# A change to a kernel

A Trainium2 kernel in raw Bass. Each change is traced through the code before it is run; then its result is given, and at the end why.

## The inputs

From the reference program:

~~~python
D_MODEL = 1024
BATCH = 1
SEQ = 256
DEPTH = 1
CHUNK = 64
NORM_EPS = 1e-5
SB_HEADS = 8
SB_HEAD_DIM = 64
SB_WIDTH = SB_HEADS * SB_HEAD_DIM
Q_BLOCK = 128
POOL_WINDOWS = (2, 4, 8, 16)
POOL_GROUPS = len(POOL_WINDOWS)
POOL_GROUP_DIM = 128
POOL_WIDTH = POOL_GROUPS * POOL_GROUP_DIM
MIX_WIDTH = SB_WIDTH + POOL_WIDTH
IN_PROJ_WIDTH = 3 * SB_WIDTH + POOL_WIDTH
N_EXPERTS = 32
TOP_K = 4
D_FF = D_MODEL
SWIGLU_LIMIT = 7.0
SWIGLU_ALPHA = 1.702
EXPERT_BLOCK = 256
kernel_name = "stickbreak_pool_hybrid_moe"
_drawn_inputs = setup_inputs
def setup_inputs(seed: int = 0) -> dict:
    key = jax.random.key(seed)
    ks = jax.random.split(key, 17)
    f32 = jnp.float32
    nrm = lambda k, shape, s: jax.random.normal(k, shape, f32) * s
    L = DEPTH
    return {
        "x": jax.random.normal(ks[0], (BATCH, SEQ, D_MODEL), f32),
        "norm1_g": 1.0 + nrm(ks[1], (L, D_MODEL), 0.02),
        "w_in": nrm(ks[2], (L, D_MODEL, IN_PROJ_WIDTH), D_MODEL ** -0.5),
        "sb_norm_g": 1.0 + nrm(ks[3], (L, SB_WIDTH), 0.02),
        "w_pool": nrm(ks[4], (L, POOL_GROUPS, POOL_GROUP_DIM, POOL_GROUP_DIM), POOL_GROUP_DIM ** -0.5),
        "pool_scale": 1.0 + nrm(ks[5], (L, POOL_GROUPS, POOL_GROUP_DIM), 0.02),
        "w_out": nrm(ks[6], (L, MIX_WIDTH, D_MODEL), MIX_WIDTH ** -0.5),
        "norm2_g": 1.0 + nrm(ks[7], (L, D_MODEL), 0.02),
        "w_router": nrm(ks[8], (L, D_MODEL, N_EXPERTS), D_MODEL ** -0.5),
        "b_router": nrm(ks[9], (L, N_EXPERTS), 0.01),
        "w_gate_up": nrm(ks[10], (L, N_EXPERTS, D_MODEL, 2 * D_FF), D_MODEL ** -0.5),
        "b_gate_up": nrm(ks[11], (L, N_EXPERTS, 2 * D_FF), 0.02),
        "w_down": nrm(ks[12], (L, N_EXPERTS, D_FF, D_MODEL), D_FF ** -0.5),
        "b_down": nrm(ks[13], (L, N_EXPERTS, D_MODEL), 0.02),
        "final_norm_g": 1.0 + nrm(ks[14], (D_MODEL,), 0.02),
    }
def setup_inputs(seed=0):
    import zlib
    import numpy as np
    out = dict(_drawn_inputs(seed))
    spreads = {}
    factors = {'b_router': 2.869, 'b_gate_up': 6.653, 'b_down': 7.547, 'final_norm_g': 2.869}
    for name, (base, spread) in spreads.items():
        noise = np.random.default_rng([zlib.crc32(name.encode()), seed]).standard_normal(out[name].shape)
        drawn = base * np.exp(spread * noise) if base else spread * noise
        out[name] = __import__('jax').numpy.asarray(drawn.astype(out[name].dtype))
    for name, factor in factors.items():
        out[name] = (out[name] * factor).astype(out[name].dtype)
    return out
~~~

## The kernel

This version passes the check below. Parts that the changes do not touch are left out, as marked.

~~~python
from contextlib import ExitStack
import concourse.bass as bass
from concourse import mybir
F32 = mybir.dt.float32
I32 = mybir.dt.int32
BF16 = mybir.dt.bfloat16
ALU = mybir.AluOpType
ACT = mybir.ActivationFunctionType
AX_X = mybir.AxisListType.X
P = 128
EPS = 1e-5
TOP_K = 4
# ... lines 13 to 15 left out
SLOTS = 64
SENTINEL = 2.0e38
TAKEN = 3.0e38
def build(nc, x, norm1_g, w_in, sb_norm_g, w_pool, pool_scale, w_out, norm2_g, w_router, b_router,
          w_gate_up, b_gate_up, w_down, b_down, final_norm_g, out):
    _, S, D = x.shape
    NIN = w_in.shape[2]
    _, NE, _, F2 = w_gate_up.shape
    F = F2 // 2
    SBW = sb_norm_g.shape[1]
    _, NG, GC, _ = w_pool.shape
    HD = 64
    TT = S // P
# ... lines 29 to 31 left out
    HALF = 512
# ... lines 33 to 35 left out
    UP_CHUNKS = KD
    DOWN_CHUNKS = KF // 2
    PER_EXPERT = UP_CHUNKS + DOWN_CHUNKS
    BODY = 4
# ... lines 40 to 49 left out
    def slot_of(n, first=False):
# ... lines 51 to 59 left out
    rows = {
# ... lines 61 to 64 left out
    with ExitStack() as ctx:
        def sb(name, shape, dt=F32):
            return ctx.enter_context(nc.sbuf_tensor(name, shape, dt))
        def sem(name):
# ... lines 69 to 75 left out
        xres = sb("xres", [P, TT, D])
# ... lines 77 to 83 left out
        scat_one = [late[:, 3584 + S * r:3584 + S * (r + 1)] for r in range(2)]
        area = sb("area", [P, 10240])
        def part(lo, n, a=None):
            v = area[:, lo:lo + n]
            return v if a is None else v.rearrange("p (a b) -> p a b", a=a)
        hT = part(0, KD * S, KD)
        mixT = [xn[:, 1, S * j:S * (j + 1)] for j in range(4)] + [part(S * j, S) for j in range(4)]
        qkT = part(2048, 2048, 8)
        vtok = part(4096, TT * SBW, TT)
        uT = part(5120, NG * (S + 16), NG)
# ... lines 94 to 96 left out
        sq = part(9824, S)
        h2T = part(0, KD * S, KD)
        xT = part(0, 1024, KD)
        gatec, upc = [part(1024 + HALF * i, HALF) for i in range(2)]
        diag = [gatec[:, tt * P:(tt + 1) * P] for tt in range(TT)]
        g2rows = part(7744, 2 * P)[0:4, :]
        wide = sb("wide", [P, D])
        ypair = wide[:]
        def ylast(r, half):
            c = HALF * (r ^ half)
            return wide[half * SLOTS:(half + 1) * SLOTS, c:c + HALF]
        hidT_all = wide[:].rearrange("p (a b) -> p a b", a=KF)
# ... lines 109 to 111 left out
        def table(lo, n):
            return small[:, TT * lo:TT * (lo + n)].rearrange("p (a b) -> p a b", a=TT)
# ... lines 114 to 117 left out
        bias = sb("bias", [P, HALF])
        row_of, sel = sb("row_of", [P, 2]), sb("sel", [P, P])
        vecs = sb("vecs", [16, P])
        vecT = sb("vecT", [P, 24])
        ident = sb("ident", [P, P])
        masks = sb("masks", [P, 4 * P])
        negtri, negones, before, headmean = [masks[:, P * i:P * (i + 1)] for i in range(4)]
        pick = masks[:, 0:2 * P].rearrange("p (a b) -> p a b", a=TT)
        lparts = [masks[:, P * (2 + tt):P * (3 + tt)] for tt in range(TT)]
        stack = sb("stack", [P, NE])
        ones = sb("ones", [P, P], BF16)
        before_b = sb("before_b", [P, P], BF16)
# ... lines 130 to 136 stand in the diff
        edge = sb("edge", [P, NG, 16])
        gate = sb("gate", [P, TT, NE])
        rank = sb("rank", [P, TT, NE + 2])
        gtab = sb("gtab", [P, TT, NE // 2 + 1, 3])
        stat = sb("stat", [P, 24])
# ... lines 142 to 144 left out
        bank = [acc[:, b // 2, (b % 2) * HALF:(b % 2 + 1) * HALF] for b in range(4)]
        bank += [ctx.enter_context(nc.psum_tensor(f"bank{i}", [P, HALF], F32)) for i in range(4, 8)]
        G1, SBG, PSC = vecT[:, 0:8], vecT[:, 8:12], vecT[:, 12:16]
        G2 = vecT[:, 16:24]
        def d_step(src, k):
            lo = (k // 2) * 2 * P
            return src[:, lo + k % 2:lo + 2 * P:2]
        BG, BU, BY, BM = bank[4], bank[5], bank[6], bank[7]
        x_in = [sem(f"x_in{i}") for i in range(TT)]
        vecs_in = [sem(f"vecs_in{i}") for i in range(4)]
        wpool_in, wrouter_in, brow_in, bdown_in, fg_in = map(
            sem, ("wpool_in", "wrouter_in", "brow_in", "bdown_in", "fg_in"))
        wqk_in = [sem(f"wqk_in{i}") for i in range(8)]
        wv_in = [sem(f"wv_in{i}") for i in range(2)]
        wu_in = [sem(f"wu_in{i}") for i in range(2)]
        wout_in = [sem(f"wout_in{i}") for i in range(4)]
        chunk_in = [sem(f"chunk_in{i}") for i in range(PLACES // 2)]
        pickr_ok, diag_ok, lg_s = map(sem, ("pickr_ok", "diag_ok", "lg_s"))
        bias_in = sem("bias_in")
        chunks_used = sem("chunks_used")
        gain_ok = sem("gain_ok")
        row_c, sel_ok = sem("row_c"), sem("sel_ok")
        out_done = sem("out_done")
        consts, ones_c, pool_c, iota_f, edge_c = map(sem, ("consts", "ones_c", "pool_c", "iota_f", "edge_c"))
        vec_t, vec_c, g1_c = sem("vec_t"), sem("vec_c"), sem("g1_c")
        warm = sem("warm")
        ssq, rtd, rinv, xn_ok = map(sem, ("ssq", "rtd", "rinv", "xn_ok"))
        tr, tr_c, tr_a, wrouter_c = map(sem, ("tr", "tr_c", "tr_a", "wrouter_c"))
        qk_ok, v_ok, u_ok, wo_half = map(sem, ("qk_ok", "v_ok", "u_ok", "wo_half"))
        q_c, k_c, v_c, v2_c, u_c = map(sem, ("q_c", "k_c", "v_c", "v2_c", "u_c"))
        win_add, win_out, mix_ok = map(sem, ("win_add", "win_out", "mix_ok"))
        z_ok, t1, t2, t3, l_add, l_ok, zc_ok, a_exp, a_ok, o_ok, o_c, sq_ok, ms_ok = map(
            sem, ("z_ok", "t1", "t2", "t3", "l_add", "l_ok", "zc_ok", "a_exp", "a_ok", "o_ok", "o_c",
                  "sq_ok", "ms_ok"))
        hs_rt, hs_inv, sbn = map(sem, ("hs_rt", "hs_inv", "sbn"))
        pool_ok, poolT_ok = sem("pool_ok"), sem("poolT_ok")
        wo_ok, x2_ok = sem("wo_ok"), sem("x2_ok")
        lp_ok, lp_c, g0_ok, x0_ok = map(sem, ("lp_ok", "lp_c", "g0_ok", "x0_ok"))
        lg_ok, lg_c, mx, ntop, t8, mr, mask_ok, ex_ok, exm_ok, den, gate_ok = map(
            sem, ("lg_ok", "lg_c", "mx", "ntop", "t8", "mr", "mask_ok", "ex_ok", "exm_ok", "den",
                  "gate_ok"))
        maskb_ok, rank_ok, rank_c, cnt_m, flag_ok, gtab_ok, gT_ok, gT_c, bd_ok = map(
            sem, ("maskb_ok", "rank_ok", "rank_c", "cnt_m", "flag_ok", "gtab_ok", "gT_ok", "gT_c",
                  "bd_ok"))
        pick_ok, info_ok, info_c, scat_ok, ga_ok, gb_ok, xa_ok, xb_ok = map(
            sem, ("pick_ok", "info_ok", "info_c", "scat_ok", "ga_ok", "gb_ok", "xa_ok", "xb_ok"))
        gc_ok, uc_ok, sig_ok, t_ok, h_ok, hT_ok, hT_c, y_lo, y_hi, comb_ok = map(
# ... lines 192 to 199 stand in the diff
            if slot >= RING + 4:
                return late[:]
            if slot >= RING:
                return part((slot - RING + 1) * CHUNK, 2 * CHUNK)
            return ring[:, slot * CHUNK:(slot + 2) * CHUNK]
        def place(slot):
            return pair_place(slot & ~1)[:, (slot % 2) * CHUNK:(slot % 2 + 1) * CHUNK]
        def up_w(slot, gu, half):
            lo = gu * F + half * HALF
            return place(slot)[:, lo:lo + HALF]
        def down_w(slot, s, half):
            lo = s * D + half * HALF
            return place(slot)[:, lo:lo + HALF]
        def head_rms(j):
            return xn[:, 0, S * j:S * (j + 1)]
        block = ctx.enter_context(nc.Block())
        @block.sync
        def _(sp):
            for tt in range(TT):
                sp.dma_start(xres[:, tt, :], x[0, tt * P:(tt + 1) * P, :]).then_inc(x_in[tt], 16)
# ... lines 220 to 222 left out
            for w, col, done in ((w_v, 2 * SBW, wv_in), (w_u, 3 * SBW, wu_in)):
                for c in range(2):
                    sp.dma_start(w[:, 4 * c:4 * c + 4, :],
                                 w_in[0, c * HALF:(c + 1) * HALF, col:col + SBW].rearrange(
                                     "(k p) n -> p k n", p=P)).then_inc(done[c], 16)
# ... lines 228 to 232 left out
            def rows_of(e, c, n):
                if c < UP_CHUNKS:
                    src = rows["wgu"][bass.ds(e * D + (c // 2) * 2 * P, 2 * P), :]
                    return src.rearrange("(p s) f -> p s f", s=2)[:, c % 2:c % 2 + n, :]
                c -= UP_CHUNKS
                src = rows["wd"][bass.ds(e * F + (c // 2) * 4 * P, 4 * P), :]
                return src.rearrange("(p s) f -> p s f", s=4)[:, 2 * (c % 2):2 * (c % 2) + 2 * n, :]
            def load_two(e, c, s):
                src = rows_of(e, c, 2)
                dst = pair_place(s).rearrange("p (s f) -> p s f", s=src.shape[1])
                sp.dma_start(dst, src).then_inc(chunk_in[s // 2], 16)
            def first_expert(e):
                for c in range(0, PER_EXPERT, 2):
# ... lines 246 to 266 left out
                    else:
                        sp.wait_ge(chunks_used, n + 2 - PLACES)
                    load_two(e, c, s)
            def load_expert(e, m0):
                for c in range(0, PER_EXPERT, 2):
                    sp.wait_ge(chunks_used, e * PER_EXPERT + (c + 1) - (RING - 1))
# ... lines 273 to 282 left out
            for r, c, m in LAST_LOADS:
                if m is None:
                    load_two(base // PER_EXPERT + 2 + r, c, RING + c - 4)
                elif m < LAST_SINGLE:
                    sp.wait_ge(chunks_used, base + m + 2 - RING)
                    load_two(base // PER_EXPERT + 2 + r, c, slot_of(m))
                else:
                    for n in range(2):
                        sp.wait_ge(chunks_used, base + m + n + 1 - RING)
                        src = rows_of(NE - 1, c + n, 1)
                        dst = place(slot_of(m) + n).rearrange("p (s f) -> p s f", s=src.shape[1])
                        sp.dma_start(dst, src).then_inc(last_in if n else chunk_in[slot_of(m) // 2], 16)
# ... lines 295 to 297 left out
            sp.dma_start(out[0, P:2 * P, HALF:D], xn[:, 1, HALF:D]).then_inc(out_done, 16)
            sp.wait_ge(out_done, 48)
        @block.gpsimd
        def _(pool):
            g = nc.gpsimd
            g.memset(ident[:], 0.0).then_inc(pool_c, 1)
# ... lines 304 to 306 left out
            g.affine_select(ident[:], ident[:], compare_op=ALU.not_equal, fill=1.0, base=0,
# ... lines 308 to 312 left out
            g.iota(iota[:], pattern=[[1, S]], base=0, channel_multiplier=0,
# ... lines 314 to 325 left out
            for gr in range(NG):
                pool.wait_ge(u_c, gr // 2 + 1)
                src = uT[:, gr, :]
                for lev in range(gr + 1):
# ... lines 330 to 334 left out
                    dst = win[lev % 2]
                    g.tensor_tensor(dst[:, 16:16 + S], src[:, 16:16 + S], src[:, 16 - w:16 - w + S],
                                    ALU.add).then_inc(win_add, 1)
                    n += 1
                    src = dst
        @block.scalar
        def _(act):
            a = nc.scalar
            for i, (src, lo, n) in enumerate(((norm1_g, 0, 8), (sb_norm_g, 8, 4),
                                              (pool_scale, 12, 4))):
                v = src[0, :, :] if len(src.shape) == 3 else src.rearrange("l (r c) -> (l r) c", c=P)
                act.dma_start(vecs[lo:lo + n, :], v).then_inc(vecs_in[i], 16)
# ... lines 347 to 349 left out
            for tt in range(TT):
                act.wait_ge(x_in[tt], 16)
                a.activation(xn[:, tt, :], xres[:, tt, :], ACT.Square,
# ... lines 353 to 361 left out
                                 bank[5 + 2 * tt][:, k * P:(k + 1) * P], ACT.Copy,
                                 scale=G1[:, 4 + k:5 + k]).then_inc(tr_a, 1)
            act.dma_start(wpool[:], w_pool[0].rearrange("g c d -> c g d")).then_inc(wpool_in, 16)
            act.dma_start(wrouter[:].rearrange("p (c s) e -> p c s e", s=2), w_router[0].rearrange(
# ... lines 366 to 372 stand in the diff
            act.wait_ge(qk_ok, 1)
            for b in range(2):
                a.activation(qkT[:, 2 * b:2 * b + 2, :],
                             bank[b][:].rearrange("p (a t) -> p a t", a=2), ACT.Copy,
# ... lines 377 to 402 left out
            def pooled_out(b):
                act.wait_ge(pool_ok, b + 1)
                for g in (2 * b, 2 * b + 1):
                    a.activation(mixT[4 + g], bank[6 + b][:, (g % 2) * S:(g % 2 + 1) * S],
                                 ACT.Copy, scale=PSC[:, g:g + 1]).then_inc(poolT_ok, 1)
            def head_root(j):
                act.wait_ge(ms_ok, j + 1)
                lo = 0 if j >= 2 else S
                a.activation(head_rms(j), bank[4 + j % 2][:, lo:lo + S], ACT.Sqrt,
# ... lines 412 to 449 left out
            def last_gains():
                for c in range(2):
                    act.wait_ge(gain_ok, c + 1)
                    a.activation(fgrow[:, c * HALF:(c + 1) * HALF], (BY, BU)[c][:], ACT.Copy).then_inc(
# ... lines 454 to 457 left out
            def fast_hidden(e, dst=hidT):
                act.wait_ge(hT_ok, e + 1)
                a.activation(dst, BG[:].rearrange("p (j t) -> p j t", j=4), ACT.Copy).then_inc(hT_c, 1)
            def fast_expert(e, r, gains=False):
# ... lines 462 to 465 left out
                act.wait_ge(chunks_used, (e + 1) * PER_EXPERT)
                lo = (r % 2) * SLOTS
                a.activation(ypair[lo:lo + SLOTS, 0:HALF], BY[0:SLOTS, :], ACT.Copy).then_inc(y_lo, 1)
# ... lines 469 to 482 left out
            with act.Else():
# ... lines 484 to 494 left out
                act.wait_ge(chunks_used, NE * PER_EXPERT - DOWN_CHUNKS)
                a.activation(ylast(0, 0), BY[0:SLOTS, :], ACT.Copy).then_inc(y30, 1)
                act.wait_ge(chunks_used, NE * PER_EXPERT)
                a.activation(ylast(1, 0), BM[0:SLOTS, :], ACT.Copy).then_inc(y31, 1)
# ... lines 499 to 511 left out
            act.dma_start(out[0, P:2 * P, 0:HALF], xn[:, 1, 0:HALF]).then_inc(out_done, 16)
        @block.vector
        def _(dve):
            v = nc.vector
            v.memset(ones[:], 1.0).then_inc(ones_c, 1)
# ... lines 517 to 540 left out
            v.tensor_scalar(row_of[64:P, :], row_of[64:P, :], -64.0, None, ALU.add).then_inc(row_c, 1)
# ... lines 542 to 554 left out
            def first_half(tt, k, n):
                dve.wait_ge(tr, 2 * tt + 1)
                v.tensor_tensor(
                    hT[:, k:k + n, tt * P:(tt + 1) * P],
                    bank[4 + 2 * tt][:, k * P:(k + n) * P].rearrange("p (k t) -> p k t", k=n),
                    G1[:, k:k + n].unsqueeze(2).to_broadcast([P, n, P]), ALU.mult).then_inc(g1_c, 1)
# ... lines 561 to 573 left out
            def softplus_head(j):
                t = lw[j % 2]
                dve.wait_ge(t3, j + 1)
                for h in range(2):
                    v.scalar_tensor_tensor(out=t[:, h, :], in0=bank[2 * (j % 2) + h][:, 0:384],
                                           scalar=0.0, in1=t[:, h, :], op0=ALU.max,
                                           op1=ALU.add).then_inc(l_add, 1)
# ... lines 581 to 593 left out
            def heads_out(j):
                dve.wait_ge(o_ok, j + 1)
                v.tensor_copy(mixT[j], bank[4 + j % 2][:, 0:S]).then_inc(o_c, 1)
# ... lines 597 to 610 left out
            v.reduce_sum(stack[:], ident[:].rearrange("p (a e) -> p e a", a=4), AX_X).then_inc(
# ... lines 612 to 639 left out
            def residual(tt, hf):
                dve.wait_ge(wo_ok, 1 if tt == 0 else 2 + hf)
                v.tensor_tensor(xres[:, tt, hf * HALF:(hf + 1) * HALF],
                                xres[:, tt, hf * HALF:(hf + 1) * HALF], bank[2 * tt + hf][:],
                                ALU.add).then_inc(x2_ok, 1)
# ... lines 645 to 662 left out
            def largest(tt):
# ... lines 664 to 666 left out
                v.scalar_tensor_tensor(out=lg[:, tt, 0:NE], in0=bank[tt][:, 2 * P:2 * P + NE],
                                       scalar=stat[:, 6 + tt:7 + tt], in1=brow[:], op0=ALU.mult,
                                       op1=ALU.add).then_inc(lg_c, 1)
# ... lines 670 to 691 left out
            def pick_rows(q, dst=pick):
                v.tensor_tensor(
                    dst.rearrange("p a (r s) -> p a r s", r=2),
                    iota[:, 1:SLOTS + 1].unsqueeze(1).unsqueeze(1).to_broadcast([P, TT, 2, SLOTS]),
                    rank[:, :, bass.ds(2 * q, 2)].unsqueeze(3).to_broadcast([P, TT, 2, SLOTS]),
                    ALU.is_equal).then_inc(pick_ok, 1)
            def scale_rows(q):
                dve.wait_ge(pick_ok, q + 1)
                for tt in range(TT):
                    d = v.tensor_scalar(pick[:, tt, :], pick[:, tt, :], stat[:, 6 + tt:7 + tt], None,
                                        ALU.mult)
                d.then_inc(pickr_ok, 1)
            def pick_scaled(q):
                for tt in range(TT):
                    for r in range(2):
                        d = v.tensor_scalar(pick[:, tt, r * SLOTS:(r + 1) * SLOTS],
# ... lines 708 to 711 left out
            def scatter_matrix(q, p):
                dve.wait_ge(info_ok, q + 1)
                v.tensor_copy(info[:], BM[:, 0:3]).then_inc(info_c, 1)
                dve.wait_ge(info_c, q + 1)
                for r in range(2):
                    lo = r * SLOTS
                    d = v.tensor_scalar(scat[p][lo:lo + SLOTS, :], iota[lo:lo + SLOTS, :],
                                        info[lo:lo + SLOTS, 2:3], info[lo:lo + SLOTS, r:r + 1],
                                        ALU.is_equal, ALU.mult)
                d.then_inc(scat_ok, 1)
            def gathered(q, p, kh, ready, done, src=BM):
                dve.wait_ge(ready, q + 1)
                v.tensor_tensor(xT[:, 4 * kh:4 * kh + 4, :],
                                src[:].rearrange("p (k t) -> p k t", k=4),
                                G2[:, 4 * kh:4 * kh + 4].unsqueeze(2).to_broadcast([P, 4, P]),
                                ALU.mult).then_inc(done, 1)
            dve.wait_ge(rank_ok, 1)
            dve.wait_ge(mask_ok, 1)
            v.scalar_tensor_tensor(out=rank[:, :, 0:NE],
                                   in0=bank[2][:, 0:TT * NE].rearrange("p (a e) -> p a e", a=TT),
                                   scalar=1.0, in1=mask, op0=ALU.add,
# ... lines 733 to 740 left out
            v.tensor_tensor(exm, ex, mask, ALU.mult).then_inc(exm_ok, 1)
            dve.wait_ge(exm_ok, 1)
            v.reduce_sum(stat[:, 12:14], exm, AX_X).then_inc(den, 1)
            dve.wait_ge(den, 1)
# ... lines 745 to 754 stand in the diff
            pick_rows(0, pick0)
            for tt in range(TT):
                v.tensor_scalar(gate[:, tt, :], exm[:, tt, :], stat[:, 14 + tt:15 + tt], None,
                                ALU.mult).then_inc(gate_ok, 1)
            dve.wait_ge(gate_ok, 2)
            dve.wait_ge(pool_c, 5)
            gathered_first(2, bank[0], ga_ok, xa_ok)
# ... lines 762 to 770 stand in the diff
                dve.wait_ge(ready[0], ready[1])
                v.tensor_scalar(gatec, gbank[:], LIMIT, None, ALU.min).then_inc(gc, 1)
                if before_up is not None:
                    dve.wait_ge(before_up[0], before_up[1])
                v.tensor_scalar(upc, ubank[:], LIMIT, -LIMIT, ALU.min, ALU.max).then_inc(uc, 1)
                dve.wait_ge(gc, n)
                dve.wait_ge(uc, n)
                v.scalar_tensor_tensor(out=upc, in0=upc, scalar=1.0, in1=gatec, op0=ALU.add,
                                       op1=ALU.mult).then_inc(tm, 1)
# ... lines 780 to 790 stand in the diff
                lo = (r % 2) * SLOTS
                v.tensor_copy(ypair[lo:lo + SLOTS, HALF:D], BY[SLOTS:P, :]).then_inc(y_hi, 1)
            def clamped(e, used):
                swiglu(e + 1, (chunks_used, used), BG, BU, gc_ok, uc_ok, sig_ok, t_ok, h_ok)
            def pair_before_last():
# ... lines 796 to 803 left out
                d.then_inc(pick_ok, 1)
# ... lines 805 to 809 left out
                v.tensor_copy(info_one, BM[:, 0:8]).then_inc(info_c, 1)
                dve.wait_ge(info_c, q + 2)
# ... lines 812 to 814 left out
                d.then_inc(scat_ok, 1)
# ... lines 816 to 819 left out
                gathered(q + 1, 0, 0, ga_ok, xa_ok)
                gathered(q + 1, 0, 1, gb_ok, xb_ok)
                rows_out(e, 1)
            def last_pair():
                used = (NE - 2) * PER_EXPERT + UP_CHUNKS
                clamped(NE - 2, used)
                choose_bias(NE - 1)
                used += UP_CHUNKS
                clamped(NE - 1, used)
                dve.wait_ge(chunks_used, used + DOWN_CHUNKS)
# ... lines 830 to 839 stand in the diff
                swiglu(2 * q + 2, (chunks_used, q * (2 * PER_EXPERT) + (PER_EXPERT + UP_CHUNKS)), BG, BU, gc_ok, uc_ok, sig_ok, t_ok, h_ok)
# ... lines 841 to 850 stand in the diff
                for tt in range(TT):
                    for dst, lo, n in ((many[0], 0, 4), (many[1], 4, 2), (many[2], 6, 2)):
                        kh, k = lo // 4, lo % 4
                        dve.wait_ge(tr, 9 + 2 * tt + kh)
                        v.tensor_tensor(
                            dst[:, :, tt * P:(tt + 1) * P],
                            bank[4 + 2 * tt + kh][:, k * P:(k + n) * P].rearrange("p (k t) -> p k t", k=n),
                            G2[:, lo:lo + n].unsqueeze(2).to_broadcast([P, n, P]),
                            ALU.mult).then_inc(tr_c, 1)
# ... lines 860 to 867 stand in the diff
                            swiglu(e * 4 + (2 * tt + hf + 1), (n_up, e * 2 + (tt + 1)), bank[hf],
                                   bank[2 + hf], gc_ok, uc_ok, sig_ok, t_ok, h_ok,
                                   (sig_ok, e * 4 + (2 * tt + hf + 1)))
                        if tt == TT - 1:
# ... lines 872 to 874 left out
                        else:
                            dve.wait_ge(chunks_used, (e + 1) * PER_EXPERT)
                        dve.wait_ge(n_acc, e * 4 + (2 * tt + 4))
                        for hf in range(2):
                            v.scalar_tensor_tensor(
                                out=xres[:, tt, hf * HALF:(hf + 1) * HALF], in0=bank[5 + hf][:],
                                scalar=gate[:, tt, bass.ds(e, 1)],
                                in1=xres[:, tt, hf * HALF:(hf + 1) * HALF], op0=ALU.mult,
                                op1=ALU.add).then_inc(n_acc, 1)
                dve.wait_ge(n_acc, 4 * NE + 4)
# ... lines 885 to 897 stand in the diff
                dve.wait_ge(frt, tt + 1)
                v.reciprocal(stat[:, 10 + tt:11 + tt], stat[:, 10 + tt:11 + tt]).then_inc(finv, 1)
                dve.wait_ge(finv, tt + 1)
            dve.wait_ge(gain_c, 2)
            dve.wait_ge(sum_ok, 2)
            v.tensor_tensor(xres[:, 1, 0:HALF], bank[2], fgrow[:, 0:HALF], ALU.mult).then_inc(fmul, 1)
# ... lines 904 to 907 left out
            v.scalar_tensor_tensor(out=xn[:, 1, HALF:D], in0=bank[3], scalar=stat[:, 11:12],
                                   in1=fgrow[:, HALF:D], op0=ALU.mult, op1=ALU.mult).then_inc(fin, 1)
        @block.tensor
        def _(pe):
            t = nc.tensor
            def mm(o, l, r, start=False, stop=False):
                return t.matmul(o, l, r, start=start, stop=stop, skip_group_check=True)
            def keep_warm(n):
                for _ in range(n):
                    mm(bank[3][:], ones[:], ones[:].unsqueeze(1).to_broadcast([P, 4, P]), start=True)
            pe.wait_ge(ones_c, 1)
            keep_warm(17)
# ... lines 920 to 922 left out
            t.transpose(bank[0][:, 0:16], vecs[:], ident[0:16, 0:16]).then_inc(vec_t, 1)
            def turn_g2():
                pe.wait_ge(vecs_in[3], 16)
                for s in range(2):
                    m = t.transpose(bank[4][:, s:8:2], g2rows[:, s::2], ident[0:4, 0:4])
                m.then_inc(vec_t, 1)
            def turn(src, tt, halves=(0, 1), stepped=True):
                for kh in halves:
                    for k in range(4):
                        lo = (4 * kh + k) * P
                        m = t.transpose(bank[4 + 2 * tt + kh][:, k * P:(k + 1) * P],
                                        d_step(src[:, tt, :], 4 * kh + k) if stepped
                                        else src[:, tt, lo:lo + P], ident[:])
# ... lines 936 to 939 left out
            for k in range(KD):
# ... lines 941 to 946 left out
                for c in range(8):
                    m = mm(bank[c // 2][:, (c % 2) * S:(c % 2 + 1) * S],
# ... lines 949 to 951 left out
            def project_v(steps):
                for k in steps:
# ... lines 954 to 957 left out
                    for tt in range(TT):
                        m = mm(bank[4 + tt][:], hT[:, k, tt * P:(tt + 1) * P], w_v[:, k, :],
# ... lines 960 to 1004 left out
            def mean_squares(j):
                pe.wait_ge(sq_ok, j + 1)
                lo = 0 if j >= 2 else S
# ... lines 1008 to 1070 left out
            def logit_steps(tt):
                for k in range(KD):
                    if k % 4 == 0:
                        if tt == 1 and k == 4:
                            keep_warm(1)
                        pe.wait_ge(tr_c, 1 + 2 * tt + k // 4)
                    m = mm(bank[tt][NE * (k % 4):NE * (k % 4 + 1), 0:P], wrouter[:, k, :],
                           h2T[:, k, tt * P:(tt + 1) * P], start=(k < 4), stop=(k >= 4))
                m.then_inc(lp_ok, 1)
            def logit_sum(tt):
                pe.wait_ge(lp_c, tt + 1)
                mm(bank[tt][:, 2 * P:2 * P + NE], lparts[tt], stack[:], start=True,
                   stop=True).then_inc(lg_ok, 1)
            pe.wait_ge(x2_ok, 1)
            turn(xres, 0, (0,))
            pe.wait_ge(x2_ok, 2)
            turn(xres, 0, (1,))
# ... lines 1088 to 1095 left out
            turn(xres, 1, (0,))
            pe.wait_ge(x2_ok, 4)
            turn(xres, 1, (1,))
            logit_steps(1)
            keep_warm(2)
            logit_sum(1)
            def add_bias(b, lo):
                mm(b[:], sel[lo:lo + 64, :], bias[lo:lo + 64, :], start=True)
# ... lines 1104 to 1106 left out
            keep_warm(2)
            pe.wait_ge(maskb_ok, 1)
            mm(bank[2][:, 0:2 * NE], before_b[:], mask_b[:].rearrange("p a e -> p (a e)"), start=True)
            mm(bank[2][:, NE:2 * NE], ones[:], mask_b[:, 0, :])
            mm(bank[2][:, 2 * NE:3 * NE], ones[:], mask_b[:, 0, :])
            mm(bank[2][:, 2 * NE:3 * NE], ones[:], mask_b[:, 1, :], stop=True).then_inc(rank_ok, 1)
            def slot_info(q, rows01=pick):
                for tt in range(TT):
# ... lines 1115 to 1155 stand in the diff
                if first:
                    pe.wait_ge(chunk_in[slot // 2], 16 * loads_of(m, True))
                else:
                    between = 16 * (PER_BODY // RING)
                    pe.wait_ge(chunk_in[slot // 2], i * between + 16 * loads_of(m, False))
                return slot
            ring_at = {(r, c + n): m if m is None else m + n for r, c, m in LAST_LOADS for n in range(2)}
            def last_slot(r, c):
                m = ring_at[r, c]
                if m is None:
                    pair = (RING + c - 4) // 2
                    pe.wait_ge(chunk_in[pair], 16 * (FIRST_PLACES.count(2 * pair) + 1))
                    return RING + c - 4
                if m == LAST_SINGLE + 1:
# ... lines 1170 to 1176 stand in the diff
                for tt in range(TT):
                    for hf in range(2):
                        m = mm(bank[2 * tt + hf][:], scat[p][:, tt * P:(tt + 1) * P],
# ... lines 1180 to 1198 stand in the diff
            def turn_hidden(e):
                pe.wait_ge(h_ok, e + 1)
                for j in range(4):
                    m = t.transpose(BG[:, j * P:(j + 1) * P], upc[:, j::4], ident[:])
                m.then_inc(hT_ok, 1)
            def down_step(c, slot, src=hidT, dst=BY):
                for s in range(2):
                    f = 2 * c + s
                    half, j = f // 4, f % 4
                    for hf in range(2):
                        m = mm(dst[hf * SLOTS:(hf + 1) * SLOTS, :],
                               src[:, j, half * SLOTS:(half + 1) * SLOTS], down_w(slot, s, hf),
                               start=(f == 0), stop=(f == KF - 1))
                m.then_inc(chunks_used, 1)
            def final_gain():
                pe.wait_ge(fg_in, 16)
                for c in range(2):
                    for r in range(4):
                        m = mm((BY, BU)[c][:, r * P:(r + 1) * P],
                               ident[0:8, 4 * c + r:4 * c + r + 1].to_broadcast([8, P]), fg,
                               start=(r == 0), stop=(r == 3))
                    m.then_inc(gain_ok, 1)
            def info_of_each(q):
                for r in range(2):
                    for tt in range(TT):
                        m = mm(BM[:, 4 * r:4 * r + 3], pick_one[r][:, tt, :], gtab[:, tt, q, :],
                               start=(r == 0 and tt == 0), stop=(r == 1 and tt == 1))
                m.then_inc(info_ok, 1)
            def combine_one(r):
                pe.wait_ge(scat_ok, NE // 2)
                pe.wait_ge((y30, y31)[r], 2)
                for tt in range(TT):
                    for hf in range(2):
                        m = mm(bank[2 * tt + hf], scat_one[r][hf * SLOTS:(hf + 1) * SLOTS,
# ... lines 1233 to 1236 left out
            def last_pair():
                e = NE - 2
                def up(r):
                    for k in range(KD):
                        slot = last_slot(r, k)
                        for gu, b in ((0, BG), (1, BU)):
                            for hf in range(2):
                                m = mm(b[hf * SLOTS:(hf + 1) * SLOTS, :],
                                       xT[:, k, r * SLOTS:(r + 1) * SLOTS], up_w(slot, gu, hf),
                                       stop=(k == KD - 1))
                        m.then_inc(chunks_used, 1)
                pe.wait_ge(sel_ok, e + 1)
                pe.wait_ge(gain_c, 2)
                add_bias(BG, 0)
                add_bias(BU, 64)
                pe.wait_ge(xb_ok, NE // 2)
                up(0)
                combine(NE // 2 - 2, 0)
# ... lines 1255 to 1264 left out
                pe.wait_ge(info_c, NE // 2)
                pe.wait_ge(hT_c, e + 2)
                for c in range(DOWN_CHUNKS):
                    if c == 2:
                        combine_one(0)
                    down_step(c, last_slot(1, UP_CHUNKS + c), hid31, BM)
                combine_one(1)
            def fast_expert(i, r, q, p, body0, not_first, last=False):
                e = 2 * q + r % 2
                m0 = r * PER_EXPERT
                cols = slice((r % 2) * SLOTS, (r % 2 + 1) * SLOTS)
                first = not not_first and r == 0
                if not first:
                    pe.wait_ge(sel_ok, e + 1)
                    add_bias(BG, 0)
# ... lines 1280 to 1301 stand in the diff
                if last and r % 2:
                    pe.wait_ge(y_lo, e)
                    pe.wait_ge(y_hi, e)
                    pe.wait_ge(uc_ok, e + 1)
# ... lines 1306 to 1311 stand in the diff
                    else:
                        slot_info(q + 1)
                else:
                    gather(q + 1, 1, xa_ok, gb_ok)
                pe.wait_ge(hT_c, e + 1)
                for c in range(DOWN_CHUNKS):
                    down_step(c, chunk_wait(i, m0 + UP_CHUNKS + c, body0))
# ... lines 1319 to 1321 left out
            def fast_body(i, experts=BODY, last=False):
                for r in range(experts):
                    fast_expert(i, r, i * 2 + (FIRST // 2 + r // 2), r // 2, False, True, last)
            with pe.If(roomy):
                fast_first()
                with pe.Fori(0, NLOOP - 1) as i:
                    fast_body(i)
# ... lines 1329 to 1335 stand in the diff
                    for kh in range(2):
                        for k in range(4):
                            m = mm(bank[4 + 2 * tt + kh][:, k * P:(k + 1) * P],
                                   d_step(xres[:, tt, :], 4 * kh + k), diag[tt], start=(k == 0),
                                   stop=(k == 3))
                        m.then_inc(tr, 1)
                pe.wait_ge(n_acc, 4)
                pe.wait_ge(tr_c, 10)
                def all_tokens(i, r, first, last=False):
                    e = r if first else i * BODY + (FIRST + r)
                    m0 = r * PER_EXPERT
                    def at(c):
                        return last_slot(r - 2, c) if last else chunk_wait(i, m0 + c, first)
                    pe.wait_ge(sel_ok, e + 1)
                    for tt in range(TT):
                        for b in range(4):
                            lo = 64 * (b // 2)
                            col = SLOTS * (b % 2)
                            mm(bank[b][:], sel[lo:lo + 64, col:col + 1].to_broadcast([64, P]),
                               bias[lo:lo + 64, :], start=True)
                        for k in range(KD):
                            slot = at(k)
                            for b in range(4):
                                m = mm(bank[b][:], many[max(0, k // 2 - 1)][:, k if k < 4 else k % 2,
# ... lines 1360 to 1362 left out
                        for hf in range(2):
# ... lines 1364 to 1367 left out
                            for j in range(4):
                                m = t.transpose(BG[:, j * P:(j + 1) * P], upc[:, j::4], ident[:])
                            m.then_inc(hT_ok, 1)
                        pe.wait_ge(hT_c, e * 4 + (2 * tt + 2))
                        pe.wait_ge(n_acc, e * 4 + (2 * tt + 4))
                        for f in range(KF):
                            slot = at(UP_CHUNKS + f // 2)
                            for hf in range(2):
                                m = mm(bank[5 + hf][:], hidT_all[:, f, :], down_w(slot, f % 2, hf),
# ... lines 1377 to 1379 left out
                        else:
                            m.then_inc(chunks_used, PER_EXPERT)
                for r in range(FIRST):
                    all_tokens(0, r, True)
                with pe.Fori(0, NLOOP - 1) as i:
                    for r in range(BODY):
                        all_tokens(i, r, False)
                for r in range(BODY):
                    all_tokens(NLOOP - 1, r, False, r >= 2)
                pe.wait_ge(n_acc, 4 * NE + 4)
                final_gain()
_INS = ["x", "norm1_g", "w_in", "sb_norm_g", "w_pool", "pool_scale", "w_out", "norm2_g", "w_router",
        "b_router", "w_gate_up", "b_gate_up", "w_down", "b_down", "final_norm_g"]
# ... lines 1393 to 1409 left out
~~~

## The check

Each version is built for the chip and then run in the instruction-level simulator with its race detector on. The run must end, and the outputs must be finite and agree with the reference within bounds. A version can fail by a data race, a semaphore race, a deadlock, NaN or inf, wrong values, a read of memory that it has not written, or a refusal by the build. The simulator fills memory that was never written with NaN and refuses most reads of bytes that still belong to an earlier tile.

## Change 1, to the kernel above

~~~diff
--- before.py
+++ after.py
@@ -130,7 +130,7 @@
         mask_b = sb("mask_b", [P, TT, NE], BF16)
         scat = [masks[:, 2 * P:4 * P], wrouter[:].rearrange("p k e -> p (k e)")]
         pick0 = scat[0].rearrange("p (a b) -> p a b", a=TT)
-        gateT, fg = scat[1][0:NE, :], vecs[0:8, :]
+        gateT, fg = scat[1][:, 0:P], vecs[0:8, :]
         many = [part(0, 4 * S, 4), masks[:].rearrange("p (a b) -> p a b", a=2),
                 small.rearrange("p (a b) -> p a b", a=2)]
         iota = sb("iota", [P, S])
@@ -192,8 +192,8 @@
             sem, ("gc_ok", "uc_ok", "sig_ok", "t_ok", "h_ok", "hT_ok", "hT_c",
                   "y_lo", "y_hi", "comb_ok"))
         n_up, n_y, n_acc = map(sem, ("n_up", "n_y", "n_acc"))
-        free4, pre_ok, gain_c, y30, y31, last_in = map(
-            sem, ("free4", "pre_ok", "gain_c", "y30", "y31", "last_in"))
+        pre_ok, gain_c, y30, y31, last_in = map(
+            sem, ("pre_ok", "gain_c", "y30", "y31", "last_in"))
         sum_ok, fsq, frt, finv, fmul, fin, fin_a = map(
             sem, ("sum_ok", "fsq", "frt", "finv", "fmul", "fin", "fin_a"))
         def pair_place(slot):
@@ -366,7 +366,10 @@
                 "(c p s) e -> p c s e", p=P, s=2)).then_inc(
                 wrouter_in, 16)
             act.dma_start(brow[:], b_router.broadcast_to([P, NE])).then_inc(brow_in, 16)
-            act.dma_start(wide[0:NE, :], b_down[0]).then_inc(bdown_in, 16)
+            for r in range(4):
+                lo = HALF * (r % 2)
+                act.dma_start(wide[32 * r:32 * (r + 1), lo:lo + HALF], b_down[0][:, lo:lo + HALF]).then_inc(
+                    bdown_in, 16)
             for r in range(4):
                 act.dma_start(bias[32 * r:32 * (r + 1), :], rows["bgu"][:, r, :]).then_inc(bias_in, 16)
             act.dma_start(fg, final_norm_g.rearrange("(r c) -> r c", c=P)).then_inc(fg_in, 16)
@@ -745,10 +748,11 @@
             dve.wait_ge(warm, 1)
             v.reciprocal(stat[:, 14:16], stat[:, 12:14]).then_inc(den, 1)
             dve.wait_ge(den, 2)
-            def gathered_first(k, src, ready, done):
-                dve.wait_ge(ready, 1)
+            def gathered_first(k, src, ready, done, n=1):
+                dve.wait_ge(ready, n)
+                lo = k % 4 * P
                 v.tensor_tensor(xT[:, k:k + 2, :],
-                                src[:, k * P:(k + 2) * P].rearrange("p (k t) -> p k t", k=2),
+                                src[:, lo:lo + 2 * P].rearrange("p (k t) -> p k t", k=2),
                                 G2[:, k:k + 2].unsqueeze(2).to_broadcast([P, 2, P]),
                                 ALU.mult).then_inc(done, 1)
             gathered_first(0, BM, g0_ok, x0_ok)
@@ -762,9 +766,8 @@
             for tt in range(TT):
                 v.tensor_copy(gtab[:, tt, 0:NE // 2, 0:2],
                               gate[:, tt, :].rearrange("p (q r) -> p q r", r=2)).then_inc(gtab_ok, 1)
-            def gate_rows():
-                dve.wait_ge(gT_ok, 1)
-                v.tensor_copy(gateT, bank[3][0:NE, 0:S]).then_inc(gT_c, 1)
+            dve.wait_ge(gT_ok, 1)
+            v.tensor_copy(gateT, bank[3][:, 0:P]).then_inc(gT_c, 1)
             dve.wait_ge(flag_ok, 2)
             crowded = dve.value_load(flag[0:1, 0:1], min_val=0, max_val=1)
             def swiglu(n, ready, gbank, ubank, gc, uc, sg, tm, hh, before_up=None):
@@ -780,11 +783,12 @@
                 dve.wait_ge(tm, n)
                 dve.wait_ge(sg, n)
                 v.tensor_tensor(upc, upc, BG[:], ALU.mult).then_inc(hh, 1)
-            def preload():
-                dve.wait_ge(free4, 1)
+            def add_x2():
+                dve.wait_ge(bd_ok, 1)
                 for tt in range(TT):
                     for hf in range(2):
-                        v.tensor_copy(bank[2 * tt + hf], xres[:, tt, hf * HALF:(hf + 1) * HALF]).then_inc(
+                        b = bank[2 * tt + hf]
+                        v.tensor_tensor(b, b, xres[:, tt, hf * HALF:(hf + 1) * HALF], ALU.add).then_inc(
                             pre_ok, 1)
             def rows_out(e, r):
                 dve.wait_ge(chunks_used, (e + 1) * PER_EXPERT)
@@ -830,10 +834,12 @@
                 v.tensor_copy(ylast(0, 1), BY[SLOTS:P, :]).then_inc(y30, 1)
                 dve.wait_ge(chunks_used, used + 2 * DOWN_CHUNKS)
                 v.tensor_copy(ylast(1, 1), BM[SLOTS:P, :]).then_inc(y31, 1)
-            def fast_pair(q, p):
+            def fast_pair(q, p, first=False):
                 pick_rows(q + 1)
                 swiglu(2 * q + 1, (chunks_used, q * (2 * PER_EXPERT) + UP_CHUNKS), BG, BU, gc_ok, uc_ok, sig_ok, t_ok, h_ok)
                 choose_bias(2 * q + 1)
+                if first:
+                    scatter_matrix(0, 0)
                 scatter_matrix(q + 1, 1 - p)
                 scale_rows(q + 1)
                 rows_out(2 * q, 0)
@@ -841,10 +847,10 @@
                 choose_bias(2 * q + 2)
                 gathered(q + 1, 1 - p, 0, ga_ok, xa_ok)
                 gathered(q + 1, 1 - p, 1, gb_ok, xb_ok)
+                if first:
+                    add_x2()
                 rows_out(2 * q + 1, 1)
             with dve.If(crowded):
-                gate_rows()
-                preload()
                 for tt in range(TT):
                     v.tensor_scalar(diag[tt], ident[:], stat[:, 6 + tt:7 + tt], None,
                                     ALU.mult).then_inc(diag_ok, 1)
@@ -860,8 +866,8 @@
                 dve.wait_ge(bd_ok, 1)
                 for tt in range(TT):
                     for hf in range(2):
-                        v.tensor_copy(xres[:, tt, hf * HALF:(hf + 1) * HALF],
-                                      bank[2 * tt + hf][:]).then_inc(n_acc, 1)
+                        rows = xres[:, tt, hf * HALF:(hf + 1) * HALF]
+                        v.tensor_tensor(rows, rows, bank[2 * tt + hf], ALU.add).then_inc(n_acc, 1)
                 with dve.Fori(0, NE) as e:
                     for tt in range(TT):
                         for hf in range(2):
@@ -885,13 +891,13 @@
                 for tt in range(TT):
                     v.tensor_copy(acc[:, tt, :], xres[:, tt, :]).then_inc(sum_ok, 1)
             with dve.Else():
-                gathered(0, 0, 1, gb_ok, xb_ok, BY)
-                gate_rows()
-                preload()
-                scatter_matrix(0, 0)
-                with dve.Fori(0, NE // BODY - 1) as i:
+                gathered_first(4, BY, g0_ok, x0_ok, 2)
+                gathered_first(6, bank[1], gb_ok, xb_ok)
+                fast_pair(0, 0, True)
+                fast_pair(1, 1)
+                with dve.Fori(0, NE // BODY - 2) as i:
                     for p in range(2):
-                        fast_pair(i * 2 + p, p)
+                        fast_pair(i * 2 + (2 + p), p)
                 pair_before_last()
                 last_pair()
             def final_inverse(tt):
@@ -1115,41 +1121,33 @@
                     m = mm(BM[:, 0:3], rows01[:, tt, :], gtab[:, tt, bass.ds(q, 1), :].rearrange(
                         "p a b -> p (a b)"), start=(tt == 0), stop=(tt == 1))
                 m.then_inc(info_ok, 1)
-            def gather(q, kh, free, done, dst=BM, used=0):
+            def gather(q, kh, free, done):
                 pe.wait_ge(pickr_ok, q + 1)
                 if free is not None:
                     pe.wait_ge(free, q + 1)
                 for k in range(4):
                     for tt in range(TT):
-                        m = mm(dst[:, k * P:(k + 1) * P], d_step(xres[:, tt, :], 4 * kh + k),
+                        m = mm(BM[:, k * P:(k + 1) * P], d_step(xres[:, tt, :], 4 * kh + k),
                                pick[:, tt, :],
                                start=(k == 0 and tt == 0), stop=(k == 3 and tt == 1))
-                        if used and k == 0 and tt == 0:
-                            m.then_inc(chunks_used, used)
                 m.then_inc(done, 1)
             def gather_first(lo, dst, done):
                 for k in (lo, lo + 1):
                     for tt in range(TT):
-                        m = mm(dst[:, k * P:(k + 1) * P], d_step(xres[:, tt, :], k), pick[:, tt, :],
+                        m = mm(dst[:, k % 4 * P:(k % 4 + 1) * P], d_step(xres[:, tt, :], k),
+                               pick[:, tt, :],
                                start=(k == lo and tt == 0), stop=(k == lo + 1 and tt == 1))
                 m.then_inc(done, 1)
             add_bias(BU, 64)
             pe.wait_ge(pickr_ok, 1)
             gather_first(0, BM, g0_ok)
             gather_first(2, bank[0], ga_ok)
-            def clear_sums():
-                pe.wait_ge(gT_c, 1)
-                for b in range(4):
-                    m = mm(bank[b], ones[:], ones[:].unsqueeze(1).to_broadcast([P, 4, P]), start=True,
-                           stop=True)
-                m.then_inc(free4, 1)
             def add_b_down():
-                pe.wait_ge(bdown_in, 16)
-                pe.wait_ge(pre_ok, 4)
-                for tt in range(TT):
-                    for hf in range(2):
-                        m = mm(bank[2 * tt + hf][:], gateT[:, tt * P:(tt + 1) * P],
-                               wide[0:NE, hf * HALF:(hf + 1) * HALF])
+                pe.wait_ge(bdown_in, 64)
+                for r in range(4):
+                    rows = slice(32 * r, 32 * (r + 1))
+                    m = mm(bank[r], gateT[rows, :], wide[rows, HALF * (r % 2):HALF * (r % 2 + 1)],
+                           start=True)
                 m.then_inc(bd_ok, 1)
             def chunk_wait(i, m, first):
                 slot = slot_of(m, first)
@@ -1170,7 +1168,9 @@
                     pe.wait_ge(last_in, 16)
                     return slot_of(m)
                 return chunk_wait(NLOOP - 1, m, False)
-            def combine(q, p):
+            def combine(q, p, wait_x2=False):
+                if wait_x2:
+                    pe.wait_ge(pre_ok, 4)
                 pe.wait_ge(scat_ok, q + 1)
                 pe.wait_ge(y_lo, 2 * q + 2)
                 pe.wait_ge(y_hi, 2 * q + 2)
@@ -1180,19 +1180,22 @@
                                ypair[:, hf * HALF:(hf + 1) * HALF])
                 m.then_inc(comb_ok, 1)
             EARLY = 2
-            def up_step(i, n, body0, k, cols):
+            def up_step(i, n, body0, k, cols, used=0):
                 slot = chunk_wait(i, n, body0)
                 for gu, b in ((0, BG), (1, BU)):
                     for hf in range(2):
                         m = mm(b[hf * SLOTS:(hf + 1) * SLOTS, :], xT[:, k, cols],
                                up_w(slot, gu, hf), stop=(k == KD - 1))
+                        if used and gu == 0 and hf == 0:
+                            m.then_inc(chunks_used, used)
                 return m
             pe.wait_ge(x0_ok, 1)
             for k in range(EARLY):
                 up_step(0, k, True, k, slice(0, SLOTS))
             pe.wait_ge(gate_ok, 2)
-            for tt in range(TT):
-                m = t.transpose(bank[3][0:NE, tt * P:(tt + 1) * P], gate[:, tt, :], ident[:])
+            for r in range(4):
+                m = mm(bank[3][32 * r:32 * (r + 1), 0:P], gate[:, r // 2, :], ident[:], start=True,
+                       stop=True)
             m.then_inc(gT_ok, 1)
             pe.wait_ge(flag_ok, 1)
             roomy = pe.value_load(flag[0:1, 1:2], min_val=0, max_val=1)
@@ -1280,22 +1283,26 @@
                     add_bias(BU, 64)
                     if r % 2 == 0:
                         pe.wait_ge(xb_ok, q + 1)
-                else:
-                    gather(0, 1, None, gb_ok, BY, EARLY)
-                    pe.wait_ge(gtab_ok, 2)
-                    pe.wait_ge(pick_ok, 1)
-                    slot_info(0, pick0)
-                    pe.wait_ge(xa_ok, 1)
                 for k in range(EARLY if first else 0, KD):
+                    if first and k == 2:
+                        pe.wait_ge(xa_ok, 1)
                     if first and k == 4:
+                        gather_first(4, BY, g0_ok)
+                        gather_first(6, bank[1], gb_ok)
+                        pe.wait_ge(x0_ok, 2)
+                    if first and k == 6:
                         pe.wait_ge(xb_ok, 1)
-                    if first and k == 6:
-                        clear_sums()
-                    up_step(i, m0 + k, body0, k, cols).then_inc(chunks_used, 1)
+                    up_step(i, m0 + k, body0, k, cols, EARLY if first and k == EARLY else 0).then_inc(
+                        chunks_used, 1)
                 if r % 2 == 0:
                     if not_first:
-                        combine(q - 1, 1 - p)
+                        combine(q - 1, 1 - p, body0 and r == 2)
                     else:
+                        pe.wait_ge(gT_c, 1)
+                        keep_warm(5)
+                        pe.wait_ge(gtab_ok, 2)
+                        pe.wait_ge(pick_ok, 1)
+                        slot_info(0, pick0)
                         add_b_down()
                 else:
                     gather(q + 1, 0, info_c, ga_ok)
@@ -1306,6 +1313,8 @@
                     final_gain()
                 turn_hidden(e)
                 if r % 2 == 0:
+                    if first:
+                        pe.wait_ge(info_c, 1)
                     pe.wait_ge(pick_ok, q + 2)
                     if last:
                         info_of_each(q + 1)
@@ -1329,7 +1338,7 @@
                 fast_body(NLOOP - 1, 2, True)
                 last_pair()
             with pe.Else():
-                clear_sums()
+                pe.wait_ge(gT_c, 1)
                 add_b_down()
                 pe.wait_ge(diag_ok, 2)
                 for tt in range(TT):
~~~

### Trace

1. Hunks in order.
   - `gateT` becomes `scat[1][:, 0:P]`, 128 rows over `wrouter`.
   - Semaphore `free4` goes.
   - `b_down` is loaded by four DMAs into four 32-row strips of `wide`, all on `bdown_in`.
   - `gathered_first` gains `n` and a column of `k % 4 * P`.
   - `gate_rows` is inlined before the branch, copying `bank[3][:, 0:P]`.
   - `preload` becomes `add_x2` on banks 0-3.
   - `fast_pair` gains `first`, which places `scatter_matrix(0, 0)` and `add_x2`.
   - The crowded branch adds the banks into `xres`.
   - The fast branch peels two pairs from its loop.
   - On PE, `gather` loses `dst` and `used`, `clear_sums` goes, and `add_b_down` becomes four `start=True` matmuls.
   - `combine` gains `wait_x2`, and `up_step` gains `used`.
   - The gate transposes become four matmuls.
   - The first expert's order changes, with an `info_c` wait before `slot_info(1)`.

2. `b_down` values. Strip r holds `b_down[:, HALF*(r%2):...]` at the same columns of `wide`. `mm(bank[3][32*r:32*(r+1), 0:P], gate[:, r // 2, :], ident[:])` gives gate.T for tile r//2: [32,128]. Then `bank[r]` = `gateT[rows].T @ wide[rows, half r%2]`, K=32, M=128, N=512. Since bank r means tt=r//2, hf=r%2, r=0..3 map to (0,0), (0,1), (1,0), (1,1). Correct. Four DMAs give 4*16=64, and the wait is 64, the full total, so no partial count can pass it.

3. Are start partitions 32, 64 and 96 legal for the PE operands? The Trainium skill's TensorE page allows tile positions 0/32/64/96 and measured four row tiles. The row tiles here write four different banks, so the PSUM page's warning on two row tiles in one bank does not apply. The gate matmuls write four quadrants of bank 3, and `first_mm` clears only the quadrants written, so none disturbs another.

4. Does `gateT` overwrite something live? It covers `wrouter`, read last by `logit_steps(1)`; the copy waits `gT_ok`, set later on PE, where matmuls complete in order. The next writer of `scat[1]` is `scatter_matrix(1, 1)`, which waits `info_ok` 2. That comes from `slot_info(1)`, issued after `add_b_down`. Closed. In the fast branch `wide` is next written after `chunks_used` 12, reached only by the down steps that follow `add_b_down`. Use of `wide` rows 32-127 before the DMA would be in lines left out; the printed lines show none.

5. First expert on PE, k=2..7. At k=2, `xa_ok` 1 covers xT[2:4]. The first matmul of that step adds EARLY=2 to `chunks_used`, and its last, a different instruction, adds 1. The total after k=7 is 2+6=8, which is the value `swiglu(1, ...)` waits for.
   At k=4, `gather_first(4, BY, g0_ok)` writes BY columns 0:256, and `gather_first(6, bank[1], gb_ok)` writes columns 256:512 of bank 1. DVE reads `lo = 4%4*P = 0` and `6%4*P = 256`. They match. For k=2 the column is 256 on both sides too.

6. Counts: `g0_ok` goes 1 then 2, with DVE waiting 2; `x0_ok` goes 1 then 2, with PE waiting 2 before k=4; `xb_ok` 1 is awaited before k=6. The later `gather(1, 1, xa_ok, gb_ok)` needs `xa_ok` 2, given by `gathered(1, .., 0)`, and raises `gb_ok` to 2, which `gathered(1, .., 1)` waits for. No offset has crept in.

7. Is `pick` overwritten while `gather_first(6)` reads it? `pick_rows(1)` follows `gathered_first(6, ...)` on DVE, which waits `gb_ok` 1, set by the last of those matmuls. Closed. `slot_info(0, pick0)` reads `pick0`, which is `scat[0]`, and `scatter_matrix(0, 0)` writes it only after `info_ok` 1.

8. BM: `slot_info(0)` writes it after `x0_ok`, so the `gathered_first(0)` read is over. DVE copies it to `info` and raises `info_c` to 1. PE now waits `info_c` 1 before `slot_info(1)` overwrites BM. `gather(1, 0, info_c, ...)` still needs `info_c` 2.
   On DVE the second copy to `info` follows the first scatter's reads in the same queue. The PSUM page calls that queue strict FIFO, and this is a write after reads, not a read after a write. The stale-read warning concerns the latter, which `dve.wait_ge(info_c, q + 1)` handles.

9. Could a cycle form? PE waits `gT_c`, whose copy DVE runs before the branch, needing only `gT_ok`, set before PE's flag load. DVE then waits `g0_ok` 2 and `gb_ok` 1, both from k=4. `h_ok` 1 comes from `swiglu`, ahead of `scatter_matrix(0, 0)`; PE waits `h_ok` in `turn_hidden`, then `info_c` 1, then `pick_ok` 2, set at the head of `fast_pair`. `scatter_matrix(1, 1)` waits for the resulting `slot_info(1)`. `add_b_down` no longer waits `pre_ok`, and `add_x2` waits `bd_ok`, long since given. Each wait points backwards.

10. Sums in banks 0-3. `start=True` clears and sets the bits over all 128 partitions and 512 columns. `add_x2` then adds x2; DVE writes leave the bits alone, as the PSUM page states, so `combine(0, ...)` accumulates onto the new data. Its r=2 call waits `pre_ok` 4. Between `bd_ok` and that call, the printed PE code writes only banks 4-7, so no bank is shared with DVE. Bank 1's gather data was read before `xb_ok` 1, and bank 0's before `xa_ok`; bank 3's copy is over at `gT_c`, before `keep_warm(5)`. Each `add_x2` instruction has one PSUM tensor input and writes fp32, which is legal.

11. Loop trips. DVE runs pairs 0 and 1, then `Fori(0, 6)` with q = i*2+2+p: first 2 and 3, middle i=3 gives 8 and 9, last 12 and 13. `pair_before_last` takes 14 and `last_pair` takes 15. Scatter parity is p = q mod 2 throughout. The body of `fast_first` is left out, but its `body0 and r == 2` case is pair 1.

12. Crowded branch: PE waits `gT_c` 1, then runs `add_b_down`. DVE adds banks into `xres` after `bd_ok` and after its `tr` waits, so the PE reads of `xres` are finished. PE rewrites banks only after `n_acc` 4. The name `rows` becomes local to the vector function; its printed lines never use the DRAM dictionary.

13. Weighing: no fault is established. The riskiest new access is `slot_info(1)` over BM while `info` is still being taken, closed by `if first: pe.wait_ge(info_c, 1)`. Next is `combine` over banks that `add_x2` rewrites, closed by `pe.wait_ge(pre_ok, 4)`. Some risk remains in unprinted uses of `wide` and in the builder's handling of row tile 96. A pass is expected.

Verdict before the run: it passes the check (chance of passing: 84 in 100).

### Result

The version failed with a data race.

~~~text
RaceCondition: Single-core race (core 0)
WRITE(stat) without proper synchronization with prior op READ(stat) which is DVE instruction #142, but this WRITE is only synchronized with DVE instructions through #141.
Prior Instruction I-1140 : DVE TensorScalarPtr wait:S[info_c]>=1 out=[dt.float32@masks_set+256:[[512, 64], [1, 256]]] in=[dt.float32@iota_set:[[256, 64], [1, 256]], dt.float32@stat_set+23:[[24, 64], [1, 1]], dt.float32@stat_set+21:[[24, 64], [1, 1]]] op0=AluOpType.is_equal reverse0=False op1=AluOpType.mult reverse1=False apply_transpose=False is_tensor_scalar_addr=False is_scalar_tensor_tensor=False is_tensor_tensor_scan=False negate_second_output=False 
Current Instruction I-1143 : DVE TensorCopy wait:S[info_ok]>=2 out=[dt.float32@stat_set+21:[[24, 128], [1, 3]]] in=[dt.float32@bank7_set:[[512, 128], [1, 3]]]  update:S[info_c]++1
~~~

## Trying a fix

The message sets a WRITE of `stat` (I-1143) against DVE #142 (I-1140), with waits covering only #141. I-1140, with output `masks_set+256` and 64 rows, is the r=0 scatter of `scatter_matrix(0, 0)`. It reads `stat` columns 23 and 21. I-1143 is the copy of `scatter_matrix(1, 1)` into columns 21 to 23, so `info` likely lies there. Change 1 put the two calls back to back; formerly the waits in `swiglu` stood between them. `info_c` 1 proves only the first copy, and `info_ok` 2 comes from PE, which waited only for that copy. Step 8's reliance on queue order is thus refused. The repair needs completion of both scatters: `scat_ok` 1, raised by the second. It belongs between the peeled calls; later pairs have `swiglu` between.

~~~diff
--- before.py
+++ after.py
@@ -841,4 +841,5 @@
                 if first:
                     scatter_matrix(0, 0)
+                    dve.wait_ge(scat_ok, 1)
                 scatter_matrix(q + 1, 1 - p)
                 scale_rows(q + 1)
~~~

The wait makes both scatter instructions complete before the second copy. It cannot deadlock, since `scat_ok` 1 is raised by DVE just before it, and the next increment comes after it, so no count shifts. The remaining risk is a fault the first one hid: `add_x2` reading banks written with `start=True` and no `stop`, or left-out uses of `wide`. The printed counts hold, so a pass is more likely than not. Chance of passing: 80 in 100.

The patched version passed the check.

The run confirms that the wait ends the reported race and that no further fault shows in this check; it was not run on a chip. The patch cures the reported fault by holding the second copy until the r = 1 scatter ends, which is needed because that scatter reads `info` too. "which waited only for that copy" is false: PE's `slot_info(1)` also follows `h_ok` 1 and `pick_ok` 2, both raised on DVE before that copy, so neither covers the scatter. The line that places `info` is left out; its location was inferred from the message, where the scatter reads `stat` columns 21 and 23 and the copy writes columns 21 to 23.

## Why change 1 failed

The deciding rule comes from the message: queue order on DVE alone does not order a write after an earlier read. The write needs an explicit drain before it, or a wait that leads back to an increment on that read or on a later compute instruction of DVE.

Before the change, `swiglu` in `fast_pair` lay between the two calls. It made DVE wait on its own later completions (`gc`, `uc`, `tm`), and it raised the `h_ok` that PE waited for before `slot_info`.

For a chip, the Trainium skill's VectorE page models an instruction as held until all earlier ones finish when its output changes start quadrant. The r = 1 output starts at partition 64 and the copy at 0, so by that model only the checker objects, and the patch states with a semaphore an order that the chip would already keep. The page gives this as a model that no vendor document describes, so the wait is the firmer ground.

The trace in hindsight. Step 8 went wrong. It met the exact pair: "the second copy to `info` follows the first scatter's reads in the same queue", and closed it with strict FIFO because "this is a write after reads". That took issue order on DVE as enough for the race detector, without looking for a semaphore.

The printed code showed the gap: in `scatter_matrix` only `d.then_inc(scat_ok, 1)` reports the reads, and `dve.wait_ge(info_c, q + 1)` orders the copy before the reads, never the reads before the next copy.

Step 9 listed the chain behind `slot_info(1)`, `h_ok`, `info_c` 1, `pick_ok` 2, but asked only whether it could deadlock. Step 13 then treated the `info_c` wait as closing the riskiest access; it protects BM from `slot_info(1)`, not `info` from its second write. Its "no fault is established" rested on step 8 and fell with it.

To carry over. When a change places two uses of one single-buffered scratch back to back on an engine, trace the second write's waits to an increment on the last read or on a later compute instruction of that engine, or look for an explicit drain between them. A semaphore raised by the first write does not cover its readers under this checker.
